# A change to a kernel

A Trainium2 kernel in raw Bass. Each change is traced through the code before it is run; then its result is given, and at the end why.

## The inputs

From the reference program:

~~~python
D_MODEL = 1024
BATCH = 1
SEQ = 256
DEPTH = 2
MEM_LEN = 256
EPS = 1e-6
D_FF = 2816
CONV_WIDTH = 3
CONV_CH = D_MODEL // 2
SWA_HEADS = 8
SWA_KV_HEADS = 2
SWA_HEAD_DIM = 64
WINDOW = 128
MOBA_HEADS = 8
MOBA_KV_HEADS = 4
MOBA_HEAD_DIM = D_MODEL // MOBA_HEADS
MOBA_BLOCK = 256
MOBA_TOPK = 3
MOBA_Q_CHUNK = 16
REL_BUCKETS = 32
REL_MAX_DIST = 128
REL_HEADS = SWA_HEADS
XA_HEADS = 4
XA_HEAD_DIM = 128
XA_W = XA_HEADS * XA_HEAD_DIM
N_EVEN = (DEPTH + 1) // 2
N_ODD = DEPTH // 2
SWA_Q_W = SWA_HEADS * SWA_HEAD_DIM
SWA_KV_W = SWA_KV_HEADS * SWA_HEAD_DIM
EVEN_IN = 3 * CONV_CH + SWA_Q_W + 2 * SWA_KV_W
EVEN_MIX = CONV_CH + SWA_Q_W
MOBA_Q_W = MOBA_HEADS * MOBA_HEAD_DIM
MOBA_KV_W = MOBA_KV_HEADS * MOBA_HEAD_DIM
ODD_IN = MOBA_Q_W + 2 * MOBA_KV_W
DEPTH_2 = 1
CHUNK = 64
D_PLE = 256
D_CONV = 512
CONV_WIDTH_2 = 31
N_HEADS_GLA = 4
D_GLA_K = 256
D_GLA_V = 512
HEAD_K = D_GLA_K // N_HEADS_GLA
HEAD_V = D_GLA_V // N_HEADS_GLA
GATE_RANK = 16
GATE_TAU = 16.0
def setup_inputs(seed=0):
    out = dict(first_inputs(seed))
    for name, value in second_inputs(seed + 1).items():
        if name != "x":
            out[name + "_2"] = value
    return out
def setup_inputs(seed=0):
    import zlib
    import numpy as np
    out = dict(_drawn_inputs(seed))
    spreads = {}
    factors = {'ffn1_norm': 3.516,
     'ev_sinks': 4.247,
     'xa_norm': 8.0,
     'mem_norm': 8.0,
     'ffn2_norm': 5.214,
     'conv_b_2': 3.878,
     'conv_ln_g_2': 3.096,
     'conv_ln_b_2': 8.0,
     'gate_b_2': 3.905,
     'gla_norm_2': 3.432,
     'ffn2_norm_2': 3.567,
     'ple_norm_2': 7.155}
    for name, (base, spread) in spreads.items():
        noise = np.random.default_rng([zlib.crc32(name.encode()), seed]).standard_normal(out[name].shape)
        drawn = base * np.exp(spread * noise) if base else spread * noise
        out[name] = __import__('jax').numpy.asarray(drawn.astype(out[name].dtype))
    for name, factor in factors.items():
        out[name] = (out[name] * factor).astype(out[name].dtype)
    return out
~~~

## The kernel

This version passes the check below. Parts that the changes do not touch are left out, as marked.

~~~python
from contextlib import ExitStack
import numpy as np
import concourse.bass as bass
from concourse import mybir
P = 128
T = 256
NT = T // P
D = 1024
KD = D // P
FF = 2816
UC = 256
BLOCK = 512
NB = 6
LAST_FF = 5 * BLOCK
HALF = 1024
MOBA_GROUPS = [g for h in (0, 4)
               for g in ((0, [h, h + 1, h + 2, h + 3], 128), (1, [h, h + 1], 256), (1, [h + 2, h + 3], 256))]
SWA_GROUPS = [MOBA_GROUPS[n] for n in (0, 3, 1, 4, 2, 5)]
# ... lines 19 to 24 stand in the diff
ACC_BEFORE_PLE = 3 * 11
ROOT_SCALE = 0.5 * 0.375 ** 3
POOL_ROOT_STEPS = 10
RAW = 3
SPL = 6
LEAD = SPL - 1
# ... lines 31 to 48 left out
AX = mybir.AxisListType
# ... lines 50 to 76 left out
    def next(self, name, n=1):
        self.seen[name] += n
        self.eng.wait_ge(self.sems[name], self.seen[name])
    def skip(self, name, n):
        self.seen[name] += n
def build(nc, a, out):
    units = []
    def col_unit(w, c0):
        units.append((COLS, w.rearrange("(k p) f -> p k f", p=P)[:, :, c0:c0 + UC]))
# ... lines 86 to 110 left out
    def cols_of(w, c0, n):
        for c in range(c0, c0 + n, UC):
            col_unit(w, c)
# ... lines 114 to 116 left out
    for l in range(2):
        ffn(a["ffn1_w_gate"][l], a["ffn1_w_up"][l], a["ffn1_w_down"][l])
        if l == 0:
# ... lines 120 to 123 left out
            for c in (512, 1024, 2048):
                col_unit(w, c)
            for c in (768, 1280, 0, 256):
                col_unit(w, c)
# ... lines 128 to 162 left out
    for u, (kind, _) in enumerate(units):
        in_slot[u % RAW] += 32 if kind in (PAIRED, BOTH) else 16
        landed.append(in_slot[u % RAW])
    with ExitStack() as ctx:
# ... lines 167 to 172 left out
        xT = sb("xT", [P, KD, 2, T], F32R)
        xT_hi, xT_lo = xT[:, :, 0, :], xT[:, :, 1, :]
# ... lines 175 to 194 left out
        bank = ctx.enter_context(nc.psum_tensor("bank", [P, 8, 512], F32))
# ... lines 196 to 204 left out
        neg_max, top = small[:, 24:48], small[:, 48:72]
# ... lines 206 to 218 left out
        q_sb = arena[:, 6144:8192].rearrange("p (h t) -> p h t", t=T)
# ... lines 220 to 275 left out
        sem = {n: ctx.enter_context(nc.semaphore(n)) for n in names}
# ... lines 277 to 308 left out
        def _(sp):
# ... lines 310 to 313 left out
            def load(u, src, i=None):
                slot = u % RAW
                if u >= RAW:
                    ready = 2 * (u - RAW) + 2
                    sp.wait_ge(sem["lo_ready"], ready if i is None else ready + LOOP_HALVES * i)
# ... lines 319 to 357 left out
            while u < len(units):
                if done < len(ffns) and u == ffns[done][0]:
                    _, gate, up, down = ffns[done]
# ... lines 361 to 395 left out
        def _(pool):
# ... lines 397 to 403 left out
            pool.wait_ge(sem["half_done"], 10)
# ... lines 405 to 446 left out
            pool.wait_ge(sem["half_done"], 2 * ffns[3][0] + 16)
# ... lines 448 to 482 left out
            pool.tensor_tensor(conv_sum, conv_acc[:, 1, :], conv_acc[:, 2, :], ALU.add).then_inc(sem["pair_summed"], 1)
# ... lines 484 to 504 left out
        def _(act):
            c = Counter(act, sem)
            v_next = [0]
            def split(i=None, v=None):
                v = v_next[0] if v is None else v
                if v >= n_half:
                    return
                slot = (v // 2) % RAW
                if v % 2 == 0 or v == 1:
                    need = landed[v // 2]
                    act.wait_ge(raw_ready[slot], need if i is None else need + 16 * LOOP_HALVES // 2 // RAW * i)
                if v >= SPL:
                    need = v - SPL + 1
                    act.wait_ge(sem["half_done"], need if i is None else need + LOOP_HALVES * i)
                src, hi, _ = raw_half(v)
                act.activation(hi, src, ACT.Copy).then_inc(sem["hi_ready"], 1)
                if i is None:
                    v_next[0] += 1
            def splits(n):
                for _ in range(n):
                    split()
# ... lines 526 to 545 left out
            def norm(gain):
                xT_his(gain, xT_hi, ks=range(4))
# ... lines 548 to 551 left out
                xT_his(gain, xT_hi, ks=range(4, KD))
                split()
            def ffn_block(f, b, i=None, first=None, after=None, opened=0):
                base = f.v0 + first_half(b) + LEAD
                plus = (lambda k, n: k if i is None else k + n * i)
                n_splits = 8 if b == 0 else (9 if b == NB - 1 else 12)
                gate_at = 4 if b else 6
                def silu():
                    act.wait_ge(sem["half_done"], plus(f.v0 + first_half(b) + gate_at, LOOP_HALVES))
                    if f.b0 or b:
                        act.wait_ge(sem["hidden_ready"], plus(2 * (f.b0 + b), 2))
# ... lines 563 to 568 left out
                def hidden_high(tiles, src_tiles):
                    act.wait_ge(sem["hid_T_ready"], plus(f.b0 + b + (1 if b == NB - 1 and tiles.start else 0), 1))
                    act.activation(hid_hi[:, tiles, :], hid_T[:, src_tiles, :], ACT.Copy).then_inc(sem["hidden_hi_ready"], 1)
                if first is not None:
                    first()
                for n in range(n_splits):
                    if n == gate_at:
                        silu()
                    split(i, base + n)
# ... lines 578 to 581 left out
                if after is not None:
                    after()
                if i is None:
                    v_next[0] = base + n_splits
# ... lines 586 to 597 left out
            def ffn(first=None, late=False):
                f = Ffn()
                f.v0, f.b0, f.late = 2 * ffns[n_ffn[0]][0], NB * n_ffn[0], late
                assert v_next[0] == f.v0 + LEAD
# ... lines 602 to 618 left out
                assert v_next[0] == f.v0 + FFN_HALVES + LEAD - 1
            def evac(n, dst, b, func=ACT.Copy, src=None):
                act.wait_ge(sem["half_done"], n)
                src = bank[:, b, :] if src is None else src
                act.activation(dst, src, func).then_inc(sem["nat_sb"], 1)
            def evac_nat(n, dst, b, func=ACT.Copy):
                act.wait_ge(sem["half_done"], n)
# ... lines 626 to 628 left out
            def evac_rows(n, dst, b, scaled=True):
                for t in range(NT):
                    if t == 0:
                        c.next("first_rows")
                    else:
                        act.wait_ge(sem["half_done"], n)
                    act.activation(dst[:, t, :], bank[:, b + t, :], ACT.Copy, scale=rstd[:, t:t + 1] if scaled else 1.0)\
                        .then_inc(sem["nat_sb"], 1)
            def halves(m):
                return m.rearrange("p (s t) -> p s t", s=2)
# ... lines 639 to 651 stand in the diff
                    if sinks:
                        nh = len(heads)
                        last = act.activation(sink_e[:, 4 * g:4 * g + nh], sink_in[:, 4 * g:4 * g + nh], ACT.Exp)
                    last.then_inc(sem["exp_ready"], 1)
                    yield g
            def probT_copies(groups, which):
                for g in range(len(groups)):
                    c.next("probT_psum")
                    if g % 2 == which:
# ... lines 661 to 672 left out
            xT_his(COL_OF["ffn1"], xT_hi, ks=range(0, 2))
            for k in range(2):
                act.wait_ge(sem[f"first{k}_loaded"], 16)
                src, hi, _ = first_tile(k)
                act.activation(hi, src, ACT.Copy).then_inc(sem["hi_ready" if k else "first_hi_ready"], 1)
            v_next[0] = 1
            xT_his(COL_OF["ffn1"], xT_hi, ks=range(2, 4))
            split()
            act.wait_ge(sem["second_part_loaded"], 16)
            src, hi, _ = raw_half(2)
            act.activation(hi, src, ACT.Copy).then_inc(sem["hi_ready"], 1)
            act.wait_ge(raw_ready[1], landed[1])
            src, hi, _ = raw_half(3)
            act.activation(hi, src, ACT.Copy).then_inc(sem["hi_ready"], 1)
            xT_his(COL_OF["ffn1"], xT_hi, ks=range(4, KD))
            v_next[0] = 4
            split()
# ... lines 690 to 694 left out
            v = v_next[0] - LEAD
            splits(3)
            evac_q(v + 2, 0)
            splits(2)
            evac_q(v + 4, 1)
# ... lines 700 to 704 left out
            act.wait_ge(sem["half_done"], v + 10)
# ... lines 706 to 712 left out
            soft = softmax_exp(SWA_GROUPS, True)
            for _ in range(4):
# ... lines 715 to 729 left out
            for n in range(2):
                act.wait_ge(sem["conv_ready"], n + 1)
                act.activation(yT_hi[:, 2 * n:2 * n + 2, :], halves(conv_y[:, n, :]), ACT.Copy).then_inc(sem["y_hi_ready"], 1)
            splits(6)
# ... lines 734 to 749 stand in the diff
                probT_copies(XA_GROUPS, 0)
                y_hi(2, lambda n: (yT_hi[:, 2 * n:2 * n + 2, :], halves(bank[:, XA_BANK + n, :])))
                splits(4)
            cross(0)
            norm(COL_OF["ffn2"])
            ffn()
            norm(COL_OF["ffn1"] + KD)
# ... lines 757 to 767 stand in the diff
            splits(2)
            for _ in range(3):
                next(soft)
            evac_rows(v + 16, v_sb, 6)
# ... lines 772 to 791 left out
            v = v_next[0] - LEAD
# ... lines 793 to 855 left out
            for n in range(2):
                c.next("out_psum")
                for i in range(2):
                    head = 2 * n + i
                    at = COL_OF["gla_2"] + head
                    act.activation(yT_hi[:, 4 + head, :], bank[:, OUT_BANKS[n], i * T:(i + 1) * T], ACT.Copy,
# ... lines 862 to 894 left out
            act.wait_ge(sem["half_done"], n_half)
# ... lines 896 to 914 left out
        def _(dve):
            c = Counter(dve, sem)
            v_next = [0]
            def link(ins, name="dve_step"):
                ins.then_inc(sem[name], 1)
                c.next(name)
            def split(i=None, v=None):
                v = v_next[0] if v is None else v
                if v >= n_half:
                    return
                dve.wait_ge(sem["hi_ready"], v + 1 if i is None else v + 1 + LOOP_HALVES * i)
                src, hi, lo = raw_half(v)
                dve.tensor_tensor(lo, src, hi.bitcast(F32), ALU.subtract).then_inc(sem["lo_ready"], 1)
                if i is None:
                    v_next[0] += 1
            def splits(n):
                for _ in range(n):
                    split()
            def rsqrt(dst, src, tmp, tmp2, done="dve_step"):
                link(dve.tensor_scalar(src, src, EPS, None, ALU.add))
                link(dve.tensor_scalar(tmp.bitcast(U32), src.bitcast(U32), 1, None, ALU.logical_shift_right))
                link(dve.tensor_scalar(dst.bitcast(U32), tmp.bitcast(U32), -1.0, float(0x5F3759DF), ALU.mult, ALU.add))
                link(dve.tensor_tensor(tmp, dst, dst, ALU.mult))
                link(dve.tensor_tensor(tmp, tmp, src, ALU.mult))
                link(dve.scalar_tensor_tensor(tmp2, tmp, -10.0 / 3, tmp, ALU.add, ALU.mult))
                link(dve.tensor_scalar(tmp2, tmp2, 0.375, 1.875, ALU.mult, ALU.add))
# ... lines 941 to 943 left out
                link(dve.scalar_tensor_tensor(dst, tmp, 1.5, dst, ALU.add, ALU.mult), done)
# ... lines 945 to 962 left out
            def norm(gain, scale, n_done, q_factor=None, n_splits=0, with_root=True):
                xT_los(gain, xT_hi, xT_lo, ks=range(4))
                dve.wait_ge(sem["half_done"], n_done)
                residual_part(1, 1, scale)
                splits(n_splits)
                xT_los(gain, xT_hi, xT_lo, ks=range(4, KD))
                split()
                if with_root:
                    rstd_of_both()
                if q_factor is not None:
# ... lines 973 to 988 left out
            def scale_copy(b):
                c.next("scale_psum")
                link(dve.tensor_copy(scale_row[:, :], bank[:, b, 0:T]), "scale_ready")
            def scaled(n, dst, b):
# ... lines 993 to 998 stand in the diff
                    .then_inc(sem["residual"], 1)
            def add_residual(scale, between=None):
                for t, n in ((0, 0), (1, 0), (0, 1)):
                    c.next("acc_ready")
                    residual_part(t, n, scale)
                    if between is not None and (t, n) == (0, 0):
                        between()
            def hidden_product(f, b, i):
                n = UC if b == NB - 1 else BLOCK
                done = 8 if b and b < NB - 1 else (4 if b else 8)
                dve.wait_ge(sem["half_done"], f.v0 + first_half(b) + done if i is None
                            else f.v0 + first_half(b) + done + LOOP_HALVES * i)
                for t in range(NT):
                    ready = 2 * (f.b0 + b) + t + 1
                    dve.wait_ge(sem["gate_done"], ready if i is None else ready + 2 * i)
# ... lines 1014 to 1016 left out
                ready = 2 * (f.b0 + b) + 2
                dve.wait_ge(sem["hidden_ready"], ready if i is None else ready + 2 * i)
# ... lines 1019 to 1029 left out
            def hidden_low(f, b, i):
                ready = f.b0 + b + 1
                dve.wait_ge(sem["hidden_hi_ready"], ready if i is None else ready + i)
# ... lines 1033 to 1035 left out
            def ffn_block(f, b, i=None, late=False, first=None, after=None, before_residual=None):
                base = f.v0 + first_half(b) + LEAD
                n_splits = 8 if b == 0 else (9 if b == NB - 1 else 12)
                if first is not None:
# ... lines 1040 to 1042 left out
                split(i, base)
# ... lines 1044 to 1048 left out
                if b == NB - 1:
                    for n in range(1, 4):
                        split(i, base + n)
                    hidden_product(f, b, i)
                    hidden_transposes(b, (0, 1, 2, 3))
                    split(i, base + 4)
                    hidden_low(f, b, i)
                    for n in range(5, 8):
                        split(i, base + n)
                    if before_residual is not None:
                        before_residual()
                    add_residual(0.5, between=lambda: split(i, base + 8))
                else:
                    for n in range(1, 8):
                        split(i, base + n)
                    hidden_product(f, b, i)
                    if b:
                        split(i, base + 8)
                    hidden_transposes(b, (0, 1))
                    if b:
                        split(i, base + 9)
                    hidden_transposes(b, (2, 3))
                    for n in range(10, n_splits):
                        split(i, base + n)
                if after is not None:
                    after()
                if i is None:
                    v_next[0] = base + n_splits
# ... lines 1077 to 1079 left out
            def ffn(late=False, first=None):
                f = Ffn()
                f.v0, f.b0 = 2 * ffns[n_ffn[0]][0], NB * n_ffn[0]
# ... lines 1083 to 1093 left out
                    ffn_block(f, 4)
                else:
                    with dve.Fori(0, NB - 2) as i:
                        ffn_block(f, 1, i)
                ffn_block(f, NB - 1, before_residual=vector_columns if n_ffn[0] == 1 else None)
# ... lines 1099 to 1105 stand in the diff
                    m = slice(4 * g, 4 * g + nh)
                    if biased:
                        dst = prob[:, g, :].rearrange("p (h k) -> p h k", k=nk)
                        link(dve.scalar_tensor_tensor(dst, bank[:, g, :].rearrange("p (h k) -> p h k", k=nk),
                                                      q_scale[:, t:t + 1],
# ... lines 1111 to 1117 stand in the diff
                                                      neg_sink[:, heads[0]:heads[0] + nh], ALU.mult, ALU.min))
                        dve.tensor_tensor(sink_in[:, m], sink[:, heads[0]:heads[0] + nh], neg_max[:, m], ALU.add)\
                            .then_inc(sem["max_ready"], 1)
                    elif biased:
                        dve.tensor_scalar(neg_max[:, m], top[:, m], -1.0, None, ALU.mult).then_inc(sem["max_ready"], 1)
                    else:
                        dve.tensor_scalar(neg_max[:, m], top[:, m], q_scale[:, t:t + 1], -1.0, ALU.mult, ALU.mult)\
                            .then_inc(sem["max_ready"], 1)
                    yield g
            def normalise(groups, sinks):
                for g, (t, heads, nk) in enumerate(groups):
# ... lines 1129 to 1131 left out
                    if sinks:
                        link(dve.tensor_tensor(den[:, m], den[:, m], sink_e[:, m], ALU.add))
                    link(dve.reciprocal(inv[:, m], den[:, m]))
                    for n in range(nh):
                        p = prob[:, g, n * nk:(n + 1) * nk]
# ... lines 1137 to 1139 left out
            def probT_copies(groups, which):
                for g in range(len(groups)):
                    c.next("probT_psum")
                    if g % 2 == which:
# ... lines 1144 to 1159 left out
            xT_los(COL_OF["ffn1"], xT_hi, xT_lo, ks=range(0, 2))
# ... lines 1161 to 1164 left out
            v_next[0] = 1
            xT_los(COL_OF["ffn1"], xT_hi, xT_lo, ks=range(2, 4))
            splits(3)
            xT_los(COL_OF["ffn1"], xT_hi, xT_lo, ks=range(4, KD))
            split()
# ... lines 1170 to 1172 left out
            v = v_next[0] - LEAD
# ... lines 1174 to 1177 left out
            split()
            scale_copy(5)
# ... lines 1180 to 1184 left out
            def conv_taps(n):
                y = halves(conv_y[:, n, :])
                w = COL_OF["conv_w"]
                for i in range(2):
                    ch = 2 * n + i
                    link(dve.tensor_scalar(y[:, i, :], conv_v[:, i, 0:T], cols[:, w + ch:w + ch + 1], None, ALU.mult))
                    for j in (1, 2):
                        wj = w + 4 * j + ch
                        link(dve.scalar_tensor_tensor(y[:, i, :], conv_v[:, i, j:j + T], cols[:, wj:wj + 1],
                                                      y[:, i, :], ALU.mult, ALU.add))
            dve.wait_ge(sem["half_done"], v + 9)
            dve.tensor_tensor(swa_k, bank[:, 4, 0:T], scale_row[:, :], ALU.mult).then_inc(sem["proj_sb"], 1)
            conv_product(0)
            split()
            conv_taps(0)
            dve.wait_ge(sem["bias_masked"], 1)
            soft = logits(SWA_GROUPS, True, True)
# ... lines 1202 to 1204 left out
            split()
            for _ in soft:
# ... lines 1207 to 1213 left out
            for _ in norms:
# ... lines 1215 to 1226 left out
            split()
            y_lo(2, lambda n: (yT_lo[:, 2 * n:2 * n + 2, :], halves(conv_y[:, n, :]), yT_hi[:, 2 * n:2 * n + 2, :]))
            v = v_next[0] - LEAD
            splits(5)
            add_residual(1.0, between=split)
# ... lines 1232 to 1239 stand in the diff
                    pass
                splits(3)
                probT_copies(XA_GROUPS, 1)
                y_lo(2, lambda n: (yT_lo[:, 2 * n:2 * n + 2, :], halves(bank[:, XA_BANK + n, :]),
                                   yT_hi[:, 2 * n:2 * n + 2, :]))
                v = v_next[0] - LEAD
                splits(3)
                add_residual(1.0, between=split)
                return v + 5
            end = cross(0, end)
            norm(COL_OF["ffn2"], scale=1.0, n_done=end)
            end = ffn()
            norm(COL_OF["ffn1"] + KD, scale=0.5, n_done=end)
            end = ffn()
# ... lines 1254 to 1262 stand in the diff
            dve.wait_ge(sem["bias_loaded"], 32)
            soft = logits(MOBA_GROUPS, False, True)
            norms = normalise(MOBA_GROUPS, False)
            for _ in range(3):
                next(soft)
            splits(2)
            for _ in soft:
                pass
            for _ in range(2):
# ... lines 1272 to 1274 left out
            for _ in norms:
# ... lines 1276 to 1281 left out
            v = v_next[0] - LEAD
            splits(7)
            add_residual(1.0, between=split)
# ... lines 1285 to 1291 left out
            v = v_next[0] - LEAD
            splits(2)
            scale_copy(7)
            dve.wait_ge(sem["half_done"], v + 2)
# ... lines 1296 to 1302 left out
            for i in range(2):
                g = COL_OF["gate_b_2"] + i
                link(dve.tensor_scalar(g_z[:, i * T:(i + 1) * T], bank[:, 7, i * T:(i + 1) * T], cols[:, g:g + 1],
                                       None, ALU.add))
            link(dve.scalar_tensor_tensor(g_l, g_z, -1.0, g_z, ALU.mult, ALU.min), "decays")
            split()
            c.next("act_step", 2)
            link(dve.scalar_tensor_tensor(g_z, g_z, 0.0, g_l, ALU.min, ALU.subtract))
            dve.tensor_tensor_scan(g_cum[:, 0:T], reset, g_z[:, 0:T], 0.0, ALU.mult, ALU.add)
            link(dve.tensor_tensor_scan(g_cum[:, T:2 * T], reset, g_z[:, T:2 * T], 0.0, ALU.mult, ALU.add), "decays")
# ... lines 1313 to 1316 left out
            split()
# ... lines 1318 to 1337 left out
            def taps(lo, hi):
                for j in range(lo, hi):
                    if j == 0:
                        link(dve.tensor_scalar(conv_acc[:, 0, :], glu[:, 0, 0:T], cols[:, w:w + 1], cols[:, at:at + 1],
                                               ALU.mult, ALU.add), "conv_tap")
                    else:
                        link(dve.scalar_tensor_tensor(conv_acc[:, 0, :], glu[:, 0, j:j + T], cols[:, w + j:w + j + 1],
                                                      conv_acc[:, 0, :], ALU.mult, ALU.add), "conv_tap")
# ... lines 1346 to 1350 left out
            for m, banks in zip((low_mask, up_mask), SCORE_BANKS):
                for h in range(2):
                    dst = score[:, h, :].rearrange("p (n t) -> p n t", n=4)
                    mask = m.bitcast(U32)[:, None, :].to_broadcast([P, 4, P])
                    link(dve.copy_predicated(dst, mask, bank[:, banks[h], :].rearrange("p (n t) -> p n t", n=4)),
# ... lines 1356 to 1362 left out
            for i in range(2):
                s = slice(i * P, (i + 1) * P)
                link(dve.scalar_tensor_tensor(state[:, 1, s], state[:, 0, s], decay[:, 4 * i + 1:4 * i + 2],
                                              bank[:, 7, s], ALU.mult, ALU.add))
# ... lines 1367 to 1403 left out
            dve.tensor_tensor(sq_c[:, 0:2, :], sq_c[:, 0:2, :], sq_c[:, 2:4, :], ALU.add).then_inc(sem["var_in"], 1)
# ... lines 1405 to 1407 left out
            link(dve.tensor_scalar(square, bank[:, 2, 0:T], EPS, None, ALU.add))
            link(dve.tensor_scalar(u.bitcast(U32), square.bitcast(U32), 1, None, ALU.logical_shift_right))
            link(dve.tensor_scalar(y.bitcast(U32), u.bitcast(U32), -1.0, float(0x5F3759DF), ALU.mult, ALU.add))
            link(dve.tensor_tensor(u, y, y, ALU.mult))
            link(dve.tensor_tensor(u, u, square, ALU.mult))
            link(dve.scalar_tensor_tensor(u, u, -10.0 / 3, u, ALU.add, ALU.mult))
            link(dve.scalar_tensor_tensor(y, u, 5.0, y, ALU.add, ALU.mult))
            link(dve.tensor_tensor(u, y, y, ALU.mult))
            link(dve.tensor_tensor(u, u, square, ALU.mult))
            link(dve.scalar_tensor_tensor(ln_rstd, u, -64.0 / 3, y, ALU.add, ALU.mult))
# ... lines 1418 to 1424 left out
            split()
# ... lines 1426 to 1436 left out
            dve.wait_ge(sem["half_done"], n_half - 4)
            def gated(t, c0, c1, d):
# ... lines 1439 to 1441 left out
                dve.tensor_tensor(x[:, t, c0:c1], x[:, t, c0:c1], gate, ALU.add).then_inc(sem["gate_added"], 1)
# ... lines 1443 to 1446 left out
            def root(base, last):
                square, y, u = (final_tmp[:, n:n + 1] for n in (1, 2, 3))
                link(dve.tensor_scalar(square, last, base, None, ALU.add))
                link(dve.tensor_scalar(u.bitcast(U32), square.bitcast(U32), 1, None, ALU.logical_shift_right))
                link(dve.tensor_scalar(y.bitcast(U32), u.bitcast(U32), -1.0, float(0x5F3759DF), ALU.mult, ALU.add))
                link(dve.scalar_tensor_tensor(u, y, square, y, ALU.mult, ALU.mult))
                link(dve.scalar_tensor_tensor(u, u, -10.0 / 3, u, ALU.add, ALU.mult))
                link(dve.scalar_tensor_tensor(y, u, 5.0, y, ALU.add, ALU.mult))
                link(dve.scalar_tensor_tensor(u, y, square, y, ALU.mult, ALU.mult))
                link(dve.scalar_tensor_tensor(final_rstd[:, 1:2], u, -64.0 / 3, y, ALU.add, ALU.mult),
# ... lines 1457 to 1464 left out
            link(dve.scalar_tensor_tensor(square, final_sq[:, 0:1], EPS, final_sq[:, 1:2], ALU.add, ALU.add))
            link(dve.tensor_scalar(u.bitcast(U32), square.bitcast(U32), 1, None, ALU.logical_shift_right))
            dve.tensor_scalar(y.bitcast(U32), u.bitcast(U32), -1.0, float(0x5F3759DF), ALU.mult, ALU.add)\
# ... lines 1468 to 1474 left out
            link(dve.scalar_tensor_tensor(base, final_sq[:, 2:3], EPS, final_sq[:, 3:4], ALU.add, ALU.add))
# ... lines 1476 to 1482 left out
        def _(pe):
            c = Counter(pe, sem)
            v_next = [0]
            def split_ready(v, i):
                pe.wait_ge(sem["lo_ready"], v + 1 if i is None else v + 1 + LOOP_HALVES * i)
            def products(dst, lhs, rhs, start, stop, shared=False):
                for n, (l, r) in enumerate(((0, 0), (0, 1), (1, 0))):
                    last = pe.matmul(dst, lhs[l], rhs[r], start=start and n == 0, stop=stop and n == 2,
                                     skip_group_check=shared)
                return last
            def w_cols(v, k, n=P):
                return tuple(m[:, v % SPL, k * n:(k + 1) * n] for m in (w_hi, w_lo))
            def xk(xs, k):
                return tuple(m[:, k, :] for m in xs)
            X, Y, MEM, HID = (xT_hi, xT_lo), (yT_hi, yT_lo), (memT_hi, memT_lo), (hid_hi, hid_lo)
            def opening(vs, product, before_last=None):
                for n, v in enumerate(vs):
                    split_ready(v, None)
                    if n == 2:
                        rest_of_x()
                    for k in range(4):
                        if n == 0:
                            c.next("xT_lo_ready")
                        product(n, k)
                for n in range(len(vs)):
                    if n == len(vs) - 1 and before_last is not None:
                        before_last()
                    for k in range(4, KD):
                        if n == 0:
# ... lines 1512 to 1517 stand in the diff
                                                  xk(X, k), n % 2 == 0 and k == 0, k == KD - 1, shared=True), before_last)
            def transposed(v, dst, xs, i=None):
                split_ready(v, i)
                for k in range(KD):
                    last = products(dst, w_cols(v, k), xk(xs, k), k == 0, k == KD - 1)
                last.then_inc(sem["half_done"], 1)
            def take():
                v_next[0] += 1
                return v_next[0] - 1
            def col_unit(b, xs):
                for f in range(2):
                    transposed(take(), bank[:, b, f * T:(f + 1) * T], xs)
            def nat_unit(b, xs):
                v = take()
                split_ready(take(), None)
# ... lines 1533 to 1538 left out
                last.then_inc(sem["half_done"], 2)
            def wide_rows(b, xs):
                for n in range(4):
                    v = take()
                    split_ready(v, None)
                    for t in range(NT):
                        for i in range(2):
                            k = 2 * n + i
                            last = products(bank[:, b + t, :], tuple(m[:, k, t * P:(t + 1) * P] for m in xs),
                                            w_cols(v, i, 512), k == 0, k == KD - 1)
                        if n == 3 and t == 0:
                            last.then_inc(sem["first_rows"], 1)
                    last.then_inc(sem["half_done"], 1)
            def row_half(v, out_of, ys, tile, start, stop, i=None, before_second=None):
                split_ready(v, i)
                for t in range(NT):
                    if t == 1 and before_second is not None:
                        before_second()
                    for n in range(2):
                        last = products(out_of(t, n), tuple(m[:, tile, t * P:(t + 1) * P] for m in ys),
                                        w_cols(v, n, 512), start, stop)
                last.then_inc(sem["half_done"], 1)
# ... lines 1561 to 1569 left out
            def last_rows(v, ys, tile):
                split_ready(v + 1, None)
                def group(t, n, ss):
                    for s in ss:
                        last = products(d_bank(t, n), tuple(m[:, tile + s, t * P:(t + 1) * P] for m in ys),
                                        w_cols(v + s, n, 512), False, s == 1)
                        if t == 1 and n == 1:
                            last.then_inc(sem["half_done"], 1)
# ... lines 1578 to 1587 left out
            def row_units(n_tiles, ys):
                for tile in range(n_tiles - 2):
                    row_half(take(), d_bank, ys, tile, tile == 0, False)
                last_rows(take(), ys, n_tiles - 2)
                take()
            def scale_broadcast(b):
                c.next("diag_ready")
                pe.matmul(bank[:, b, 0:T], unit_sq[:, :], diag[:, :, :].rearrange("p t i -> p (t i)"), start=True,
                          stop=True).then_inc(sem["scale_psum"], 1)
            n_ffn = [0]
            def ffn(late=False, first_up=None, first_transposes=None):
                v0, b0 = 2 * ffns[n_ffn[0]][0], NB * n_ffn[0]
                n_ffn[0] += 1
                assert v_next[0] == v0
                def block_tile(v, b, t, k, kk):
                    return products(bank[:, b + t, :], tuple(m[:, k, t * P:(t + 1) * P] for m in X), w_cols(v, kk, 512),
                                    k == 0, k == KD - 1)
                def block_half(v, b, n, i=None):
                    split_ready(v, i)
# ... lines 1607 to 1609 left out
                    last.then_inc(sem["half_done"], 1)
                def gate_up(b, i=None, before_up=None):
                    v = v0 + first_half(b)
                    ready = 2 * (b0 + b)
                    pe.wait_ge(sem["gate_done"], ready if i is None else ready + 2 * i)
# ... lines 1615 to 1620 left out
                    pe.wait_ge(sem["hidden_ready"], ready if i is None else ready + 2 * i)
                    if before_up is not None:
# ... lines 1623 to 1625 left out
                def down(b, i=None, v=None, between=None):
                    ready = b0 + b + 1
                    pe.wait_ge(sem["hidden_lo_ready"], ready if i is None else ready + i)
# ... lines 1629 to 1631 left out
                    for s in range(4):
                        row_half(v + s, d_bank, HID, s, b == 0 and i is None and s == 0, False, i)
                        if s == 1 and between is not None:
                            between()
                def first_halves(n_half):
                    v = v0 + n_half
                    n, b = 2 * (n_half // 4) + n_half % 2, 2 * (n_half // 2 % 2)
                    if first_transposes is not None and n_half == 0:
                        pe.wait_ge(sem["first_lo_ready"], 1)
                    else:
                        split_ready(v, None)
                    for t in range(NT):
                        for kk in range(2):
                            if b == 0 and t == 0:
                                c.next("xT_lo_ready")
                            if first_transposes is not None and (n_half, t, kk) == (0, 0, 1):
                                split_ready(v, None)
                            last = block_tile(v, b, t, 2 * n + kk, kk)
                    last.then_inc(sem["half_done"], 1)
                for n in range(8):
                    if n == 2:
                        if first_transposes is not None:
# ... lines 1654 to 1660 left out
                if first_up is not None:
                    first_up()
                def down_first():
                    if first_up is not None:
# ... lines 1665 to 1675 left out
                    with pe.Fori(0, NB - 3) as i:
                        gate_up(2, i)
                        down(1, i, v0 + first_half(2) + 8)
                gate_up(NB - 1)
                v = v0 + first_half(NB - 1) + 4
# ... lines 1681 to 1691 stand in the diff
                for n in range(len(heads)):
                    for g, h in zip(pair, (heads[n], others[n])):
                        last = pe.matmul(bank[:, g, n * nk:(n + 1) * nk], q_of(h, t), k_of(h, nk), start=True, stop=True)
                        if n == len(heads) - 1:
                            last.then_inc(sem["scores"], 1)
            def transpose_probs(groups):
                for g, (t, heads, nk) in enumerate(groups):
# ... lines 1699 to 1705 left out
            def values(groups, v_of, out_of, last_of):
                for g, (t, heads, nk) in enumerate(groups):
                    c.next("probT_odd" if g % 2 else "probT_even")
                    for n, h in enumerate(heads):
                        for kb in range(nk // P):
                            blk = n * (nk // P) + kb
                            last = pe.matmul(out_of(h, t), v_of(h, kb), probT[:, g, blk * P:(blk + 1) * P],
                                             start=kb == 0, stop=kb == nk // P - 1)
# ... lines 1714 to 1740 left out
            def keep_busy(n):
                for _ in range(n):
# ... lines 1743 to 1760 left out
            two_units()
            scale_broadcast(5)
            col_unit(6, X)
            col_unit(7, X)
            pe.wait_ge(sem["scale_ready"], 1)
            for b in (4, 5):
                transposed(take(), bank[:, b, 0:T], X)
            c.next("q_ready", 2)
            c.next("proj_sb")
            for pair in ((0, 1), (2, 3), (4, 5)):
                score_pair(SWA_GROUPS, pair,
                           lambda h, t: q_sb[64 * (h // 4):64 * (h // 4) + 64, h % 4, t * P:(t + 1) * P],
                           lambda h, nk: swa_k[64 * (h // 4):64 * (h // 4) + 64, 0:nk])
# ... lines 1774 to 1779 left out
            col_unit(6, X)
            c.next("nat_sb")
            col_unit(7, X)
            for b in (6, 7):
                c.next("nat_sb")
                col_unit(b, X)
# ... lines 1786 to 1790 left out
            row_half(take(), d_bank, Y, 4, True, False, before_second=lambda: c.next("y_lo_ready", 2))
            row_half(take(), d_bank, Y, 5, False, False)
            c.next("y_lo_ready")
            for tile in (6, 7):
                row_half(take(), d_bank, Y, tile, False, False)
            c.next("y_lo_ready", 2)
            for tile in (0, 1):
                row_half(take(), d_bank, Y, tile, False, False)
# ... lines 1799 to 1814 stand in the diff
                       lambda h, t: bank[:, XA_BANK + h // 2, (h % 2) * T + t * P:(h % 2) * T + (t + 1) * P],
                       ((1, 1), (1, 3)))
                c.next("y_lo_ready")
                for tile in (0, 1):
                    row_half(take(), d_bank, Y, tile, tile == 0, False)
                c.next("y_lo_ready")
                last_rows(take(), Y, 2)
                take()
# ... lines 1823 to 1835 stand in the diff
            wide_rows(6, X)
            for b in (6, 7):
                c.next("nat_sb")
                col_unit(b, MEM)
            transpose_probs(MOBA_GROUPS)
# ... lines 1841 to 1844 left out
            for tile in range(4):
                row_half(take(), d_bank, Y, tile, tile == 0, False)
            c.next("y_lo_ready", 2)
            for tile in (4, 5):
                row_half(take(), d_bank, Y, tile, False, False)
            last_rows(take(), Y, 6)
            take()
# ... lines 1852 to 1854 left out
            rank_v = (take(), take())
            q_v = (take(), take())
            def rank_half(n, first_wait):
                split_ready(rank_v[n], None)
                for k in range(4 * n, 4 * n + 4):
                    if first_wait:
                        c.next("xT_lo_ready")
                    last = products(bank[:, 0, 0:T], w_cols(rank_v[n], k % 4), xk(X, k), k == 0, k == KD - 1)
                last.then_inc(sem["half_done"], 1)
            def q_part(n, ks):
                split_ready(q_v[n], None)
                for k in ks:
                    last = products(bank[:, 1, n * T:(n + 1) * T], w_cols(q_v[n], k), xk(X, k), n == 0 and k == 0,
# ... lines 1868 to 1874 left out
            q_part(0, range(4, KD)).then_inc(sem["half_done"], 1)
            q_part(1, range(4, KD)).then_inc(sem["half_done"], 1)
            transposed(take(), bank[:, 3, 0:T], X)
            scale_broadcast(7)
            transposed(take(), bank[:, 3, T:2 * T], X)
# ... lines 1880 to 1886 left out
            for b in (1, 2, 4, 5):
                col_unit(b, X)
# ... lines 1889 to 1891 left out
            for banks, (k, q) in zip(SCORE_BANKS, ((k_neg, q_dec), (k_pos, q_neg))):
                c.next("gla_operands")
                for tt in range(NT):
                    for i in range(2):
                        at = (2 * tt + i) * P
                        for h in range(2):
                            last = pe.matmul(bank[:, banks[h], at:at + P], tile_at(k, i, tt, h), tile_at(q, i, tt, h),
# ... lines 1899 to 1908 left out
            wide_rows(1, X)
            c.next("proj_sb")
            nat_unit(5, X)
# ... lines 1912 to 1924 left out
            for ch in (0, 2, 1):
                tt, r = ch // 2, ch % 2
                for h in range(2):
                    for i in range(2):
                        head = 2 * i + h
                        at = (2 * tt + i) * P if r == 0 else i * P
                        last = pe.matmul(bank[64 * h:64 * h + 64, 6 + r, at:at + P],
                                         k_nat[64 * r:64 * r + 64, (2 * tt + i) * P + 64 * h:(2 * tt + i) * P + 64 * h + 64],
                                         g_v[64 * r:64 * r + 64, tt, head * P:(head + 1) * P], start=True, stop=True)
# ... lines 1934 to 1937 left out
            for tt in range(NT):
                for i in range(2):
                    at = (2 * tt + i) * P
                    for h in range(2):
                        head = 2 * i + h
# ... lines 1943 to 1993 left out
            for tile in range(4):
# ... lines 1995 to 2002 left out
                last.then_inc(sem["half_done"], 1)
# ... lines 2004 to 2012 left out
            last.then_inc(sem["half_done"], 2)
            vs = [take() for _ in range(4)]
            split_ready(vs[-1], None)
            for t in range(NT):
                for n in range(2):
                    for v, tile in zip(vs, range(4, KD)):
                        last = products(gate_bank(t, n), tuple(m[:, tile, t * P:(t + 1) * P] for m in X),
                                        w_cols(v, n, 512), False, tile == KD - 1)
                        if t == 1 and n == 1:
                            last.then_inc(sem["half_done"], 1)
# ... lines 2023 to 2045 left out
~~~

## The check

Each version is built for the chip and then run in the instruction-level simulator with its race detector on. The run must end, and the outputs must be finite and agree with the reference within bounds. A version can fail by a data race, a semaphore race, a deadlock, NaN or inf, wrong values, a read of memory that it has not written, or a refusal by the build. The simulator fills memory that was never written with NaN and refuses most reads of bytes that still belong to an earlier tile. The race detector takes semaphore waits and drains, with what follows from them, as order. Queue order serves between TensorE's matmuls and transposes, except in the row-tile case below; on another engine it does not order a compute instruction's write after an earlier compute instruction's read, whatever the distance. It also counts as data races, when nothing orders them, two engines on one PSUM bank and 32-partition quadrant, reads included; two matmuls from different row tiles of one tiling mode into one bank and quadrant; and two Pool instructions in which different Q7 cores both read or both write the same 16 partitions, the cores being counted from each operand's start partition. A wait on an engine's compute instruction covers its earlier compute instructions. Most reads of SBUF or PSUM bytes last written under another tensor's name are refused, padding included.

## Change 1, to the kernel above

~~~diff
--- before.py
+++ after.py
@@ -19,6 +19,7 @@
 PROBT_BANK = (0, 1, 6, 7, 2, 3)
 XA_GROUPS = [(t, [h, h + 1], 256) for h in (0, 2) for t in range(2)]
 XA_BANK = 2
+XA_BANKS = ((2, 3, 4, 5), (4, 5, 2, 3))
 PROJ_BEFORE_2 = 1 + 2
 NAT_BEFORE_2 = 7 + 4 + 2 + 4
 BROADCASTS_BEFORE_2 = 2
@@ -639,13 +640,13 @@
             def evac_q(n, b):
                 act.wait_ge(sem["half_done"], n)
                 act.activation(q_sb[:, 2 * b:2 * b + 2, :], halves(bank[:, b, :]), ACT.Copy).then_inc(sem["q_ready"], 1)
-            def softmax_exp(groups, sinks, from_psum=False):
+            def softmax_exp(groups, sinks, from_psum=None):
                 for g, (t, heads, nk) in enumerate(groups):
                     c.next("max_ready")
                     for n in range(len(heads)):
                         m = 4 * g + n
                         dst = prob[:, g, n * nk:(n + 1) * nk]
-                        src = bank[:, XA_BANK + g, n * nk:(n + 1) * nk] if from_psum else dst
+                        src = bank[:, from_psum[g], n * nk:(n + 1) * nk] if from_psum else dst
                         last = act.activation(dst, src, ACT.Exp, bias=neg_max[:, m:m + 1],
                                               scale=q_scale[:, t:t + 1] if from_psum else 1.0,
                                               accum_out=den[:, m:m + 1])
@@ -734,16 +735,13 @@
             def cross(l):
                 norm(COL_OF["xa"] + KD * l)
                 v = v_next[0] - LEAD
-                splits(3)
-                evac_q(v + 2, 0)
-                splits(2)
-                evac_q(v + 4, 1)
+                splits(5)
                 if l == 0:
                     for n in range(2):
                         evac(v + 6 + 2 * n, mem_k[:, 2 * n:2 * n + 2, :], 4 + n, src=halves(bank[:, 4 + n, :]))
                         splits(2)
                     v += 4
-                for _ in softmax_exp(XA_GROUPS, False, from_psum=True):
+                for _ in softmax_exp(XA_GROUPS, False, from_psum=XA_BANKS[l]):
                     pass
                 splits(2)
                 evac_rows(v + 8, mem_v, 6, scaled=False)
@@ -757,11 +755,7 @@
             ffn()
             norm(COL_OF["mix"] + KD)
             v = v_next[0] - LEAD
-            splits(1)
-            for n in range(4):
-                splits(2)
-                evac_q(v + 2 + 2 * n, n)
-            splits(4)
+            splits(13)
             soft = softmax_exp(MOBA_GROUPS, False)
             for _ in range(3):
                 next(soft)
@@ -993,6 +987,9 @@
                 dve.wait_ge(sem["half_done"], n)
                 dve.tensor_tensor(dst, halves(bank[:, b, :]), scale_row[:, None, :].to_broadcast([P, 2, T]), ALU.mult)\
                     .then_inc(sem["proj_sb"], 1)
+            def sum_q(n, head, b):
+                dve.wait_ge(sem["half_done"], n)
+                dve.tensor_reduce(q_sb[:, head, :], bank[:, b, :].rearrange("p (s t) -> p t s", s=2), AX.X, ALU.add)                    .then_inc(sem["q_ready"], 1)
             def residual_part(t, n, scale):
                 part = x[:, t, n * 512:(n + 1) * 512]
                 dve.scalar_tensor_tensor(part, d_bank(t, n), scale, part, ALU.mult, ALU.add)\
@@ -1099,7 +1096,7 @@
                 return f.v0 + FFN_HALVES
             def halves(m):
                 return m.rearrange("p (s t) -> p s t", s=2)
-            def logits(groups, sinks, biased):
+            def logits(groups, sinks, biased, banks=None):
                 for g, (t, heads, nk) in enumerate(groups):
                     c.next("scores")
                     nh = len(heads)
@@ -1111,7 +1108,7 @@
                                                       bias[:, heads[0]:heads[0] + nh, T - nk:T], ALU.mult, ALU.add))
                         link(dve.tensor_reduce(top[:, m], dst, AX.X, ALU.max))
                     else:
-                        link(dve.tensor_reduce(top[:, m], bank[:, XA_BANK + g, :].rearrange("p (h k) -> p h k", k=nk),
+                        link(dve.tensor_reduce(top[:, m], bank[:, banks[g], :].rearrange("p (h k) -> p h k", k=nk),
                                                AX.X, ALU.max))
                     if sinks:
                         link(dve.scalar_tensor_tensor(neg_max[:, m], top[:, m], -1.0,
@@ -1232,8 +1229,16 @@
             end = v + 8
             def cross(l, end):
                 norm(COL_OF["xa"] + KD * l, scale=1.0, n_done=end, q_factor=128.0 ** -0.5, n_splits=1 - l)
-                splits(6 if l == 0 else 2)
-                for _ in logits(XA_GROUPS, False, False):
+                v = v_next[0] - LEAD - (1 - l)
+                if l == 1:
+                    split()
+                for n in range(4):
+                    sum_q(v + 1 + n, n, n)
+                    if l == 0 or n == 1:
+                        split()
+                if l == 0:
+                    splits(2)
+                for _ in logits(XA_GROUPS, False, False, XA_BANKS[l]):
                     pass
                 splits(2)
                 for _ in normalise(XA_GROUPS, False):
@@ -1254,9 +1259,13 @@
             norm(COL_OF["mix"] + KD, scale=0.5, n_done=end, q_factor=128.0 ** -0.5)
             diagonal()
             v = v_next[0] - LEAD
-            splits(3)
-            scale_copy(7)
-            splits(5)
+            for n in range(8):
+                if n != 3:
+                    split()
+                sum_q(v + 1 + n, n, n)
+                if n == 5:
+                    scale_copy(0)
+            split()
             for n in range(2):
                 scaled(v + 10 + 2 * n, k_sb[:, 2 * n:2 * n + 2, :], 4 + n)
                 splits(2 if n == 0 else 1)
@@ -1512,6 +1521,19 @@
                             c.next("xT_lo_ready")
                         last = product(n, k)
                     last.then_inc(sem["half_done"], 1)
+            def wide_half(b, v, k):
+                pe.matmul(bank[:, b, :], w_cols(v, k)[0], xT[:, k], start=k == 0, stop=False, skip_group_check=True)
+                return pe.matmul(bank[:, b, 0:T], w_cols(v, k)[1], xT_hi[:, k, :], start=False, stop=k == KD - 1,
+                                 skip_group_check=True)
+            def wide_transposed(b):
+                v = take()
+                split_ready(v, None)
+                for k in range(KD):
+                    last = wide_half(b, v, k)
+                last.then_inc(sem["half_done"], 1)
+            def wide_opening():
+                vs = [take() for _ in range(4)]
+                opening(vs, lambda n, k: wide_half(n, vs[n], k))
             def two_units(before_last=None):
                 vs = [take() for _ in range(4)]
                 opening(vs, lambda n, k: products(bank[:, n // 2, (n % 2) * T:(n % 2 + 1) * T], w_cols(vs[n], k),
@@ -1681,11 +1703,11 @@
                 down(NB - 2, None, v, between=vectors if n_ffn[0] == 1 else None)
                 down(NB - 1, None, v + 4)
                 v_next[0] = v0 + FFN_HALVES
-            def score_groups(groups, q_of, k_of, which=None, b0=0):
-                for g in range(len(groups)) if which is None else which:
+            def score_groups(groups, q_of, k_of, which, banks=range(6)):
+                for g in which:
                     t, heads, nk = groups[g]
                     for n, h in enumerate(heads):
-                        last = pe.matmul(bank[:, b0 + g, n * nk:(n + 1) * nk], q_of(h, t), k_of(h, nk), start=True, stop=True)
+                        last = pe.matmul(bank[:, banks[g], n * nk:(n + 1) * nk], q_of(h, t), k_of(h, nk), start=True, stop=True)
                     last.then_inc(sem["scores"], 1)
             def score_pair(groups, pair, q_of, k_of):
                 (t, heads, nk), (_, others, _) = (groups[g] for g in pair)
@@ -1799,16 +1821,16 @@
             last_rows(take(), Y, 2)
             take()
             def cross(l):
-                two_units()
+                wide_opening()
                 if l == 0:
                     for b in (4, 5):
                         col_unit(b, MEM)
                 for which in ((0, 1), (2, 3)):
-                    c.next("q_ready")
+                    c.next("q_ready", 2)
                     if l == 0:
                         c.next("nat_sb")
                     score_groups(XA_GROUPS, lambda h, t: q_sb[:, h, t * P:(t + 1) * P], lambda h, nk: mem_k[:, h, :],
-                                 which, XA_BANK)
+                                 which, XA_BANKS[l])
                 wide_rows(6, MEM)
                 transpose_probs(XA_GROUPS)
                 values(XA_GROUPS, lambda h, kb: mem_v[:, kb, h * P:(h + 1) * P],
@@ -1823,13 +1845,19 @@
             cross(0)
             ffn()
             ffn()
-            two_units()
-            col_unit(2, X)
-            scale_broadcast(7)
-            for b in (3, 4, 5):
+            wide_opening()
+            wide_transposed(4)
+            wide_transposed(5)
+            c.next("q_ready")
+            scale_broadcast(0)
+            wide_transposed(6)
+            wide_transposed(7)
+            for b in (4, 5):
+                c.next("q_ready", 4 if b == 4 else 1)
                 col_unit(b, X)
             for which in ((0, 1, 2), (3, 4, 5)):
-                c.next("q_ready", 3 if which[0] == 0 else 1)
+                if which[0] == 0:
+                    c.next("q_ready", 2)
                 c.next("proj_sb")
                 score_groups(MOBA_GROUPS, lambda h, t: q_sb[:, h, t * P:(t + 1) * P],
                              lambda h, nk: k_sb[:, h // 2, 0:nk], which)
~~~

### Trace

1. The diff, in order.
- `XA_BANKS`: score banks (2,3,4,5) for layer 0 and (4,5,2,3) for layer 1.
- `softmax_exp`: reads `bank[:, from_psum[g], ...]`.
- ACT `cross`: both `evac_q` calls go; `splits(5)` stays.
- ACT mix: four `evac_q` calls go; 1+8+4 = 13 splits stay.
- DVE `sum_q`: waits on `half_done`, reduces a PSUM bank into `q_sb[:, head, :]`, increments `q_ready`.
- DVE `logits`: takes a bank table.
- DVE `cross`: computes `v`, issues four `sum_q` between splits.
- DVE mix: eight `sum_q`, with `scale_copy(0)` after the sixth.
- PE `wide_half`, `wide_transposed`, `wide_opening`: one head per bank, 512 columns.
- PE `score_groups`: takes a bank table.
- PE `cross`: opens banks 0 to 3, waits `q_ready` by 2 per pair of groups.
- PE mix: banks 0 to 7 for heads, `scale_broadcast(0)`, then k in banks 4 and 5.

2. Arithmetic of `wide_half`. The first matmul sends `xT[:, k]`, [P, 2, 256], against `w_hi` into all 512 columns: w_hi·x_hi in 0:256 and w_hi·x_lo in 256:512. The second adds w_lo·x_hi into 0:256. Adding the two halves gives the same three products as `products`. `start` falls on k = 0, one group per bank, so the 2 KiB zero region that the Trainium skill's PSUM page describes harms no other group. Columns 256:512 never see `stop=True`; that page says the last flag behaves as an ordinary accumulate, and the call sets `skip_group_check=True`. The numbers close.

3. Legality of `sum_q`. VectorE may read PSUM, and one PSUM tensor input is within its rule. The input is viewed [P, 256, 2] and the output is [P, 256], so the shapes fit. The dtype of `q_sb` comes from the arena, whose declaration is left out; a builder objection to the sum's output type cannot be settled from the printed lines.

4. Counts of `q_ready`. Layer 0 and layer 1 each give 4 increments and take 2+2. Mix gives 8 and takes 1+4+1+2 = 8. Earlier, SWA gives 2 from ACT and PE takes 2 before the later DVE increments can start. The totals agree.

5. Does DVE wait for the right half in layer 0? Let V be PE's half index when `cross(0)` starts. The output projection before it is six `row_half` calls plus a `last_rows` pair: 8 halves. DVE sets `v = v_next[0] - LEAD`, then `end = v + 8`. `norm` waits `half_done` to reach `end` before `residual_part(1, 1, scale)`. A value below V would read the last accumulator bank too early. A value above V would stall, since the opening increments `half_done` only in its second loop, after `rest_of_x()` and the remaining `xT_lo_ready` waits. So `end` = V and the old `v` is V-8.

6. Split count up to `cross(0)`. With `v_next` = V-8+5 = V-3: `splits(5)` gives V+2, the `between=split` in `add_residual` runs once and gives V+3. `norm` with `n_splits=1` runs `splits(1)` and `split()`, giving V+5. Part of `norm` is left out. In the mix section, `norm` has the same `q_factor` and `n_splits=0`. The block ends on `base + 9`; ACT's assert for the same count puts the exit at V+4, and one split makes V+5. There `scaled(v + 10, ...)` must name halves 4+2+2+2 = 10, so no hidden split exists in `norm`.

7. The new line is `v = v_next[0] - LEAD - (1 - l)`. For l = 0 it is V+5-5-1 = V-1. The calls are `sum_q(v + 1 + n, n, n)`, so head 0 waits for V, head 1 for V+1, head 2 for V+2, head 3 for V+3. In `opening`, the increment for bank n brings the count to V+n+1. Does head 0's wait prove bank 0 finished? V was already reached before the opening, as step 5 has DVE waiting for it. The reduce of bank 0 is therefore not ordered after the matmuls on k = 4..7 into bank 0. Heads 1 to 3 are one short in the same way.

8. Could another wait stand in? The DVE instructions just before are the `xT_los`, which feed PE, and the root steps; neither waits on PE's product. The `split` before and after waits only `hi_ready` from ACT. ACT's split of index s waits `half_done` at s-5. The last split before head 0 has index V+4, so it implies at most V-1. No printed wait covers bank 0. PE needs DVE's last `xT_lo_ready` to finish, so the overlap is close in time as well.

9. Layer 1 for comparison. There the subtraction is 0. The splits inside `cross` must leave both layers at the same lead before `ffn`, which makes `v_next` V+5 after its norm, so `v` = V and head n waits V+n+1. That layer is aligned. Its scores go first to banks 4 and 5 after heads 0 and 1, then to 2 and 3 after all four heads, which protects banks 2 and 3.

10. Layer 0's score banks. Groups 0 and 1 are written to banks 2 and 3 after `c.next("q_ready", 2)`, which proves only heads 0 and 1 read. Heads 2 and 3 sit in banks 2 and 3. Does the memory projection close this? Its last half is V+7 and waits `lo_ready` V+8. DVE splits index V+5 after head 0, V+6 after head 1 and V+7 after head 2, so head 2's read of bank 2 is ordered. Head 3's `sum_q` comes after split V+7, and the extra `nat_sb` wait is on ACT's copy of bank 4. Group 1's matmul into bank 3 is unordered with that read. This is a second fault.

11. Mix banks. Eight `sum_q` wait V+1 to V+8 against opening plus four wide units: aligned. `scale_broadcast(0)` follows one `q_ready`, so bank 0 is read first. `col_unit(4)` follows 1+4 = 5 heads, covering bank 4; `col_unit(5)` follows the sixth. `scale_copy(0)` follows head 5 in DVE's order and depends on PE work that needs only head 0. No cycle shows. The last two heads are waited on before the scores.

12. Weighing. The early reduce of bank 0 in layer 0 is met first: VectorE reads a bank that TensorE still writes, with no wait between, on every schedule. The bank 3 overwrite comes after it. An unseen builder rule on the reduce's output type is the main alternative. The forecast is a data race in PSUM.

Verdict before the run: it fails with a data race (chance of passing: 5 in 100).

### Result

The version failed with a data race.

~~~text
PsumBankConflict: PSUM bank conflict (core 0): DVE READ(bank) and the earlier PE WRITE(bank) both use PSUM bank 0, partitions 0-31, and nothing orders them: the earlier instruction is PE instruction #1507 and engine DVE is only synchronized with PE instructions through #1483.
Prior Instruction I-7347 :  PE Matmult out=[dt.float32@bank_set:[[4096, 128], [1, 256]]] in=[dt.float32r@xT_set+3584:[[4096, 128], [1, 256]], dt.float32r@w_lo_set+2944:[[6144, 128], [1, 128]]] start_tensor_calc=False stop_tensor_calc=True tile_size=(128, 128) tile_position=(0, 0)  update:S[half_done]++1
Current Instruction I-3656 : DVE TensorReduce wait:S[half_done]>=92 out=[dt.float32@arena_set+6144:[[12288, 128], [1, 256]]] in=[dt.float32@bank_set:[[4096, 128], [1, 256], [256, 2]]] op=AluOpType.add axis=AxisListType.X  update:S[q_ready]++1
~~~

## Trying a fix

Step 7 found it: the DVE TensorReduce waits for 92, which is V, while PE #1507 raises `half_done` to 93. Dropping `- (1 - l)` supplies V+1 to V+4. Step 10's overwrite of bank 3 needs all four `q_ready` counts before layer 0's first scores.

~~~diff
--- before.py
+++ after.py
@@ -1230,5 +1230,5 @@
             def cross(l, end):
                 norm(COL_OF["xa"] + KD * l, scale=1.0, n_done=end, q_factor=128.0 ** -0.5, n_splits=1 - l)
-                v = v_next[0] - LEAD - (1 - l)
+                v = v_next[0] - LEAD
                 if l == 1:
                     split()
@@ -1827,5 +1827,6 @@
                         col_unit(b, MEM)
                 for which in ((0, 1), (2, 3)):
-                    c.next("q_ready", 2)
+                    if l == 1 or which[0] == 0:
+                        c.next("q_ready", 4 - 2 * l)
                     if l == 0:
                         c.next("nat_sb")
~~~

Each layer 0 reduce now waits for its own bank, and no score overwrites bank 3 before head 3 is read. Layer 0 takes four `q_ready` counts at once and layer 1 takes 2+2, so later counts are unchanged. The sums need only opening halves whose splits are already issued, so no cycle appears. Mix counts agree as well. Remaining risk lies in left-out arena lifetimes and in the columns without a stop flag; a pass is likely. Chance of passing: 84 in 100.

The patched version passed the check.

The pass confirms that layer 0's four reduces and its first scores are ordered, with the rest of the kernel; the patched version was not run on a chip. The patch cures the fault. The `q_ready` hunk was not run alone, so its need rests on the code. It gives up the overlap of group 0's scores with head 3's reduce. A wait for the fourth count just before group 1's matmuls would be the narrower place.

## Why change 1 failed

The check decides the case: two engines on one PSUM bank and quadrant must be ordered, reads included. The same rule covers bank 3. Before the change, `evac_q` waited for V+2 and V+4, and layer 0's scores went to banks 2 to 5 (the first two groups to 2 and 3), apart from q in 0 and 1. A chip could give wrong results too: the Trainium skill's PSUM page gives `PSUM_COLLISION` and mostly wrong reads for simultaneous access; an early read can take an unfinished sum.

The trace in hindsight. Step 7 decided it and holds. Step 12's "on every schedule" fits the missing wait, not an overlap in time: the message calls the PE write the earlier instruction and reports only that nothing orders the two.

Step 6 rested on left-out lines of `norm`; the printed wait value supports its count. Step 3's open doubt is settled: the reduce was built, with float32 output in the arena.

Step 10's second fault, bank 3 overwritten after only two `q_ready`, was never reported, as the check stopped first and the patch mended both at once. It holds on a recount: split V+7 precedes head 3's `sum_q`, so `lo_ready` at V+8 does not cover that read.

To carry over. When a consumer of PSUM moves to another engine, recompute its awaited count from the producer's starting half on every branch. Then check that each reuse of a bank is ordered after all of its new readers, by a wait of its own or through one that already covers them, as `lo_ready` does for bank 2 here.
